# A change to a kernel

A Trainium2 kernel in Tile for eight cores. Each change is traced through the code before it is run; then its result is given, and at the end why.

## The inputs

From the reference program:

~~~python
D_MODEL = 1024
BATCH = 1
SEQ = 2048
DEPTH = 2
DEC_BATCH = 1
DEC_SEQ = 512
PAST_LEN = 128
N_MIXERS = 2
EPS = 1e-6
N_MEM = 256
MEM_HEADS = 4
MEM_HDIM = 64
MEM_WIDTH = MEM_HEADS * MEM_HDIM
MLA_HEADS = 12
QK_NOPE = 64
QK_ROPE = 32
QK_HEAD = QK_NOPE + QK_ROPE
V_HEAD = 64
Q_LORA = 384
KV_LORA = 256
MLA_WIDTH = MLA_HEADS * V_HEAD
ROPE_BASE = 10000.0
Q_BLOCK = 128
CHUNK = 128
SG_GROUPS = 8
SG_WIDTH = 768
SG_GDIM = SG_WIDTH // SG_GROUPS
BRANCH = MLA_WIDTH + MEM_WIDTH
IN_A = Q_LORA + KV_LORA + QK_ROPE + MEM_WIDTH + BRANCH
IN_B = 2 * SG_WIDTH + MEM_WIDTH + BRANCH
N_A = (DEPTH + 1) // 2
N_B = DEPTH // 2
kernel_name = 'hybrid_mla_sgu_memory_encoder'
_drawn_inputs = setup_float32
def setup_float32(seed: int = 0) -> dict:
    key = jax.random.key(0)
    ks = jax.random.split(key, 22)
    f = jnp.float32
    def nrm(k, shape, scale):
        return jax.random.normal(k, shape, f) * scale
    def gain(k, shape):
        return 1.0 + 0.02 * jax.random.normal(k, shape, f)
    return {
        'x_prompt': nrm(ks[0], (BATCH, SEQ, D_MODEL), 1.0),
        'x_sample': nrm(ks[1], (DEC_BATCH, DEC_SEQ, D_MODEL), 1.0),
        'mem_prompt': nrm(ks[2], (BATCH, N_MEM, D_MODEL), 1.0),
        'mem_sample': nrm(ks[3], (DEC_BATCH, N_MEM, D_MODEL), 1.0),
        'ln_g': gain(ks[4], (DEPTH, D_MODEL)),
        'w_in_a': nrm(ks[5], (N_A, D_MODEL, IN_A), D_MODEL ** -0.5),
        'a_qlat_g': gain(ks[6], (N_A, Q_LORA)),
        'a_kvlat_g': gain(ks[7], (N_A, KV_LORA)),
        'a_w_uq': nrm(ks[8], (N_A, Q_LORA, MLA_HEADS * QK_HEAD), Q_LORA ** -0.5),
        'a_w_ukv': nrm(ks[9], (N_A, KV_LORA, MLA_HEADS * (QK_NOPE + V_HEAD)), KV_LORA ** -0.5),
        'a_q_norm_g': gain(ks[10], (N_A, QK_HEAD)),
        'a_k_norm_g': gain(ks[11], (N_A, QK_HEAD)),
        'w_in_b': nrm(ks[12], (N_B, D_MODEL, IN_B), D_MODEL ** -0.5),
        'b_v_norm_g': gain(ks[13], (N_B, SG_WIDTH)),
        'b_w_s': nrm(ks[14], (N_B, SG_GROUPS, CHUNK, CHUNK), CHUNK ** -0.5),
        'b_bias': 1.0 + 0.1 * jax.random.normal(ks[15], (N_B, SG_GROUPS, CHUNK), f),
        'mem_norm_g': gain(ks[16], (DEPTH, D_MODEL)),
        'w_mem_kv': nrm(ks[17], (DEPTH, D_MODEL, 2 * MEM_WIDTH), D_MODEL ** -0.5),
        'mem_q_norm_g': gain(ks[18], (DEPTH, MEM_HDIM)),
        'mem_k_norm_g': gain(ks[19], (DEPTH, MEM_HDIM)),
        'w_out': nrm(ks[20], (DEPTH, BRANCH, D_MODEL), BRANCH ** -0.5),
    }
def setup_float32(seed=0):
    import zlib
    import numpy as np
    out = dict(_drawn_inputs(seed))
    spreads = {}
    factors = {'ln_g': 4.082,
     'a_qlat_g': 8.0,
     'a_kvlat_g': 8.0,
     'a_q_norm_g': 8.0,
     'a_k_norm_g': 8.0,
     'b_v_norm_g': 8.0,
     'mem_norm_g': 8.0,
     'mem_q_norm_g': 8.0,
     'mem_k_norm_g': 8.0}
    for name, (base, spread) in spreads.items():
        noise = np.random.default_rng([zlib.crc32(name.encode()), seed]).standard_normal(out[name].shape)
        drawn = base * np.exp(spread * noise) if base else spread * noise
        out[name] = __import__('jax').numpy.asarray(drawn.astype(out[name].dtype))
    for name, factor in factors.items():
        out[name] = (out[name] * factor).astype(out[name].dtype)
    return out
def setup_inputs():
    return {k: jnp.asarray(v).astype(jnp.bfloat16) for k, v in setup_float32(0).items()}
~~~

## The kernel

This version passes the check below. Parts that the changes do not touch are left out, as marked.

~~~python
import numpy as np
import concourse.bass as bass
import concourse.tile as tile
from concourse import mybir
ACT = mybir.ActivationFunctionType
ALU = mybir.AluOpType
AX = mybir.AxisListType
F32 = mybir.dt.float32
F16 = mybir.dt.float16
BF16 = mybir.dt.bfloat16
EPS = 1e-6
NT = 3
GROUP = [list(range(8))]
PKA, PKB, PQA, PQB, PW = 0, 256, 512, 768, 896
SKA, SKB, SQA, SQB, SW = 0, 128, 256, 384, 512
ALL8 = ("core_a", "core_b", "hbm")
def input_shard_spec():
    return {
        "x_prompt": (None, ALL8, None),
        "x_sample": (None, ("core_a", "core_b"), None),
        "mem_prompt": (None, ALL8, None),
        "mem_sample": (None, ALL8, None),
    }
def _rope_tables():
    inv = 1.0 / (10000.0 ** (np.arange(0, 32, 2, dtype=np.float32) / np.float32(32)))
    ang = np.arange(2048, dtype=np.float32)[:, None] * inv[None, :].astype(np.float32)
    c, s = np.cos(ang), np.sin(ang)
    return np.concatenate([c, c, s, -s], axis=1).astype(np.float32)
def kernel(tc, ins, outs):
    nc = tc.nc
    pe, act, dve, pool, sp = nc.tensor, nc.scalar, nc.vector, nc.gpsimd, nc.sync
    from contextlib import ExitStack
    with ExitStack() as top:
        cst = top.enter_context(tc.tile_pool(name="cst", bufs=1))
        wrk = top.enter_context(tc.tile_pool(name="wrk", bufs=2))
        per = top.enter_context(tc.tile_pool(name="per", bufs=1))
# ... lines 37 to 45 left out
        def ps_one(name, dt=F32, shape=(128, 512)):
            return ps[0].tile(list(shape), dt, name=name, tag="mm", bufs=6)
        def ps_tr(name, dt=F16, shape=(128, 8, 128)):
            return ps[0].tile(list(shape), dt, name=name, tag="tr", bufs=1 if ps[2] == "psum2" else 2)
        def ps_st(name):
            return ps[0].tile([128, 512], F32, name=name, tag="st", bufs=3)
        def ps_s(name):
            return ps[0].tile([128, 512], F32, name=name, tag="S", bufs=2)
# ... lines 54 to 69 stand in the diff
        a1c = a1.__enter__()
        p1a = tc.tile_pool(name="p1a", bufs=1, side="right")
        p1ac = p1a.__enter__()
        p1 = tc.tile_pool(name="p1b", bufs=1, side="right")
        p1c = p1.__enter__()
        x_in = per.tile([128, NT, 1024], BF16, name="x_in")
        for t in range(2):
            sp.dma_start(out=x_in[:, t, :], in_=ins["x_prompt"][0, t * 128:(t + 1) * 128, :])
        sp.dma_start(out=x_in[:, 2, :], in_=ins["x_sample"][0, :, :])
        pid = pool.partition_id()
        tab = p1c.tile([128, NT, 64], F32, name="tab")
# ... lines 81 to 83 left out
        vr = cst.tile([64, 128], BF16, name="vr")
        vr2 = cst.tile([64, 128], BF16, name="vr2")
        gq_r = p1c.tile([128, 96], BF16, name="gq_r")
        gk_r = p1c.tile([128, 96], BF16, name="gk_r")
        dve.memset(vr[:], 1.0)
        dve.memset(vr2[:], 1.0)
        act.dma_start(out=vr[0:16, :], in_=ins["ln_g"].rearrange("l (k p) -> (l k) p", p=128))
        act.dma_start(out=vr[32:35, :], in_=ins["a_qlat_g"].rearrange("l (k p) -> (l k) p", p=128))
        act.dma_start(out=vr[35:37, :], in_=ins["a_kvlat_g"].rearrange("l (k p) -> (l k) p", p=128))
        pool.dma_start(out=gq_r[:], in_=ins["a_q_norm_g"][0:1, :].to_broadcast([128, 96]))
        pool.dma_start(out=gk_r[:], in_=ins["a_k_norm_g"][0:1, :].to_broadcast([128, 96]))
        pool.dma_start(out=vr2[37:38, 0:96], in_=ins["a_q_norm_g"][:, :])
        pool.dma_start(out=vr2[38:39, 0:96], in_=ins["a_k_norm_g"][:, :])
        pool.dma_start(out=vr2[16:32, :], in_=ins["mem_norm_g"].rearrange("l (k p) -> (l k) p", p=128))
        for half in range(2):
            pool.dma_start(out=vr2[39:41, half * 64:(half + 1) * 64], in_=ins["mem_q_norm_g"][:, :])
            pool.dma_start(out=vr2[41:43, half * 64:(half + 1) * 64], in_=ins["mem_k_norm_g"][:, :])
        def wload(pool_, src, kt, n0, n1, name, eng=sp, parts=1):
            t = pool_.tile([128, kt, n1 - n0], BF16, name=name)
            v = src.rearrange("(k p) n -> p k n", p=128)
            step = kt // parts
            for i in range(parts):
# ... lines 106 to 127 stand in the diff
        dve.tensor_copy(vc[:], vps[:])
        lng = [vc[:, l * 8:(l + 1) * 8] for l in range(2)]
        latg = vc[:, 32:37]
        mhalf = cst.tile([128, 16], F32, name="mhalf")
        pool.memset(mhalf[:], -0.5)
        def rsqrt(out, mean, eps_done=False):
            n, f = mean.partition_size(), mean.free_size()
            if not eps_done:
                me = wrk.tile([128, f], F32, name="me", bufs=3)
                pool.tensor_scalar_add(me[0:n, :], mean, EPS)
                mean = me[0:n, :]
            pool.tensor_tensor(out=out, in0=mean, in1=mhalf[0:n, 0:f], op=ALU.pow)
        epsc = cst.tile([128, 1], F32, name="epsc")
        dve.memset(epsc[:], EPS)
        def act_rsqrt(out, ss, scale, bias):
            act.activation(out, ss, ACT.Sqrt, scale=scale, bias=bias)
            dve.reciprocal(out, out)
        def bc(ap, axis, n):
            u = ap.unsqueeze(axis)
# ... lines 147 to 179 stand in the diff
        dve.scalar_tensor_tensor(out=tv[1], in0=tv[0], scalar=96 ** -0.5, in1=bc(gq_r[:, 64:96], 1, 2 * NT),
                                 op0=ALU.mult, op1=ALU.mult)
        dve.tensor_tensor(out=tv[2], in0=tv[0], in1=bc(gk_r[:, 64:96], 1, 2 * NT), op=ALU.mult)
        STp = p1c.tile([96, 8, PW], F16, name="STp")
        STs = p1c.tile([96, 8, SW], F16, name="STs")
        SVp = p1c.tile([128, 8, 4, 65], F16, name="SVp")
        SVs = p1c.tile([128, 8, 2, 65], F16, name="SVs")
        pool.memset(SVp[:, :, :, 64:65], 2.0)
        pool.memset(SVs[:, :, :, 64:65], 2.0)
        kr = p1c.tile([128, NT, 32], F32, name="kr")
        kss = p1c.tile([128, NT], F32, name="kss")
        latT = p1c.tile([128, 5, NT * 128], F16, name="latT")
        def rope_apply(eng, out, x, tabt, heads, tmp_name):
            p_c = p1c.tile([128, heads, 32], F32, name=tmp_name + "c", bufs=2)
            p_s = p1c.tile([128, heads, 32], F32, name=tmp_name + "s", bufs=2)
            eng.tensor_tensor(out=p_c[:], in0=x, in1=bc(tabt[:, 0:32], 1, heads), op=ALU.mult)
# ... lines 196 to 203 stand in the diff
                lt = hA[:, k, t * 128:(t + 1) * 128]
                pe.matmul(plk[:, 0:288], lt, w_lat[:, k, 384:672], start=(k == 0), stop=(k == 7))
                pe.matmul(plq[:, 0:384], lt, w_lat[:, k, 0:384], start=(k == 0), stop=(k == 7))
            sq = wrk.tile([128, 1024], F16, name="sq", bufs=2)
            ms = wrk.tile([128, 2], F32, name="ms2", bufs=3)
            act.activation(sq[:, 384:640], plk[:, 0:256], ACT.Square, scale=256 ** -0.5, accum_out=ms[:, 1:2])
            act.activation(sq[:, 0:384], plq[:, 0:384], ACT.Square, scale=384 ** -0.5, accum_out=ms[:, 0:1])
            act.activation(sq[:, 640:672], plk[:, 256:288], ACT.Square, scale=96 ** -0.5, accum_out=kss[:, t:t + 1])
# ... lines 212 to 221 stand in the diff
            dve.tensor_tensor(out=latT[:, :, t * 128:(t + 1) * 128], in0=pt[:, 0:5, :], in1=bc(latg, 2, 128), op=ALU.mult)
        def qkv_gen(t):
            tsl = slice(t * 128, (t + 1) * 128)
            ST, SV = (STp, SVp) if t < 2 else (STs, SVs)
            o = t * 128 if t < 2 else 0
            KA, KB, QA, QB = (PKA + o, PKB + o, PQA + o, PQB) if t < 2 else (SKA, SKB, SQA, SQB)
            s2 = ST[:].rearrange("p (j u) c -> p j u c", u=2)
            kT = p1c.tile([128, 12, 96], F16, name="kR", bufs=2)
            ss = wrk.tile([128, 12], F32, name="kssh", bufs=2)
            rk = wrk.tile([128, 12], F32, name="rk12", bufs=2)
            qR = p1c.tile([128, 12, 96], F16, name="qR", bufs=2)
            qss = wrk.tile([128, 12], F32, name="qssh", bufs=2)
            rq = wrk.tile([128, 12], F32, name="rq12", bufs=2)
            qn = p1c.tile([128, 12, 32], F32, name="qn", bufs=2)
            for c in range(3):
                c4 = slice(c * 4, (c + 1) * 4)
                kp = ps_one("kvp")
                for k in range(2):
                    pe.matmul(kp[:], latT[:, 3 + k, tsl], w_ukv[:, k, c * 512:(c + 1) * 512], start=(k == 0), stop=(k == 1))
                kv = kp[:].rearrange("p (h d) -> p h d", d=128)
                sq = wrk.tile([128, 4, 64], F32, name="sqk", bufs=3)
                act.activation(sq[:], kv[:, :, 0:64], ACT.Square)
                dve.tensor_reduce(out=ss[:, c4], in_=sq[:], axis=AX.X, op=ALU.add)
                act_rsqrt(rk[:, c4], ss[:, c4], 1.0 / 96, kss[:, t:t + 1])
                if c < 2:
                    act.copy(SV[:, c4, t if t < 2 else 0, 0:64], kv[:, :, 64:128])
                else:
                    v8 = SV[:].rearrange("p (j u) s d -> p j u s d", u=2)
                    for u in range(2):
                        act.copy(v8[:, :, u, 2 + t if t < 2 else 1, 0:64], kv[:, :, 64:128])
# ... lines 252 to 271 stand in the diff
                pe.transpose(pk[0:96, h, :], kT[:, h, :], ident[:])
            dve.tensor_copy(ST[:, :, KA:KA + 128], pk[0:96, :, :])
            pk2 = ps_tr("kTp2")
            for h in range(4):
# ... lines 276 to 281 stand in the diff
            act.activation(ST[:, :, QA:QA + 128], pq[0:96, :, :], ACT.Copy, scale=gvec[:])
            pq2 = ps_tr("qTp2")
            for h in range(4):
                pe.transpose(pq2[0:96, h, :], qR[:, 8 + h, :], ident[:])
            for u in range(2):
                if t == 2 or u == t:
                    dve.tensor_scalar_mul(s2[:, :, u, QB:QB + 128], pq2[0:96, 0:4, :], gvec[:])
        def interleave(*gens):
            gens = list(gens)
            while gens:
                for g in list(gens):
                    if next(g, "end") == "end":
                        gens.remove(g)
        def exchange(RT, ST, RV, SV):
            with tc.collective(replica_groups=GROUP, shared_outs=[RT[0:96], RV[:]], sems=2) as cc:
                inc = cc.remote_dma_broadcast_einops(RT[0:96], ST[:], remote_sem=cc.sems[0], rearrange="R d S c -> S d R c")
# ... lines 298 to 346 stand in the diff
            i1 = cc.remote_dma_broadcast_einops(KM[:], KMs[:], remote_sem=cc.sems[0], repeat="R p c -> S p R c")
            i2 = cc.remote_dma_broadcast_einops(vbuf[:], VMs[:], remote_sem=cc.sems[1], repeat="R p c -> S R p c")
            cc.wait_inc(cc.sems[0], i1, acquire=[KM[:]])
            cc.wait_inc(cc.sems[1], i2, acquire=[vbuf[:]])
        VM = per.tile([128, 2, 2, 512], F16, name="VM")
        for s in range(2):
            for c in range(2):
                for r in range(4):
                    sp.dma_start(out=VM[r * 32:(r + 1) * 32, s, c, :], in_=vbuf[c * 4 + r, s * 32:(s + 1) * 32, :])
        p1.__exit__(None, None, None)
# ... lines 357 to 383 stand in the diff
            for pr in range(2):
                pe.transpose(qpt[:, pr, :], qm[:, t, pr * 128:(pr + 1) * 128], ident[:])
            qT = wrk.tile([128, 2, 128], F16, name="qmTs", bufs=3)
            dve.tensor_copy(qT[:], qpt[:, 0:2, :])
            yield
            sc = [ps_one("mS")[:].rearrange("p (a k) -> p a k", a=2) for _ in range(2)]
            for h in range(4):
                a, b = h // 2, h % 2
# ... lines 392 to 394 left out
            for b in range(2):
                dve.tensor_reduce(out=nm[:].rearrange("p (a b) -> p a b", a=2)[:, :, b], in_=sc[b], axis=AX.X, op=ALU.max, negate=True)
            P = wrk.tile([128, 4, 256], F16, name="mP", bufs=2)
            sm = wrk.tile([128, 4], F32, name="msum", bufs=3)
            for h in range(4):
                act.activation(P[:, h, :], sc[h % 2][:, h // 2, :], ACT.Exp, bias=nm[:, h:h + 1], accum_out=sm[:, h:h + 1])
            rc = wrk.tile([128, 4], F32, name="mrc", bufs=3)
            dve.reciprocal(rc[:], sm[:])
            yield
            ptp = ps_tr("mPT")
            for h in range(4):
                for c in range(2):
                    pe.transpose(ptp[:, h * 2 + c, :], P[:, h, c * 128:(c + 1) * 128], ident[:])
            PTm = wrk.tile([128, 8, 128], F16, name="mPTs", bufs=2)
            dve.tensor_copy(PTm[:], ptp[:])
            yield
            op = ps_one("mO")
# ... lines 412 to 416 left out
            dve.tensor_tensor(out=om[:], in0=op[:, 0:256].rearrange("p (h d) -> p h d", d=64), in1=bc(rc[:], 2, 64), op=ALU.mult)
            dve.scalar_tensor_tensor(out=og, in0=om[:].rearrange("p h d -> p (h d)"), scalar=0.5, in1=gs, op0=ALU.mult, op1=ALU.mult)
        OSp = apc.tile([128, 8, 3, 64], F16, name="OSp")
        OSs = apc.tile([128, 8, 2, 64], F16, name="OSs")
        zer = cst.tile([128, 128], F16, name="zer")
        pool.memset(zer[:], 0.0)
        mpads = []
        for i in range(2):
            mpd = apc.tile([128, 4, 128], F16, name=f"mpad{i}")
            pool.memset(mpd[:], 0.0)
            mpads.append(mpd)
# ... lines 428 to 430 left out
        for hd in range(2):
            kb = PKA if hd == 0 else PKB
            for b in range(4 if hd == 0 else 2):
                B = Blk()
                keys = [(R, t) for R in range(8) for t in range(2)]
                B.kT = [RTp[0:97, R, kb + t * 128:kb + (t + 1) * 128] for R, t in keys]
                B.v = [RVp[:, R, hd * 2 + t, :] for R, t in keys]
                B.kchunks = [RTp[0:96, 2 * c:2 * c + 2, kb:kb + 256] for c in range(4)]
                if hd == 0:
                    B.q = RTp[:, 2 * b:2 * b + 2, PQA:PQA + 256].rearrange("p r (t c) -> p r t c", t=2)
                    B.qt = [RTp[0:96, 2 * b + i // 2, PQA + (i % 2) * 128:PQA + (i % 2 + 1) * 128] for i in range(4)]
                    B.out = [(OSp[:, 2 * b + r, 0:2, :], slice(2 * r, 2 * r + 2)) for r in range(2)]
                else:
                    B.q = RTp[:, 4 * b:4 * b + 4, PQB:PQB + 128]
                    B.qt = [RTp[0:96, 4 * b + i, PQB:PQB + 128] for i in range(4)]
                    B.out = [(OSp[:, 4 * b:4 * b + 4, 2, :], slice(0, 4))]
                blocks.append(B)
        for hd in range(2):
# ... lines 449 to 451 left out
            B.kT = [RTs[0:97, R, kb:kb + 128] for R in (0, 2, 4, 6)]
            B.v = [RVs[:, R, hd, :] for R in (0, 2, 4, 6)]
            B.kchunks = [RTs[0:96, 0:8:2, kb:kb + 128]]
            B.q = RTs[:, 0:8:2, qb:qb + 128]
            B.qt = [RTs[0:96, 2 * i, qb:qb + 128] for i in range(4)]
            o = OSs[:].rearrange("p (j u) s d -> p j u s d", u=2)
            B.out = [(o[:, :, u, hd, :], slice(0, 4)) for u in range(2)]
            blocks.append(B)
        psum_phase("psum2")
        parts = {}
        pend = []
        def s_item(bi, i, c):
            B = blocks[bi]
            n = len(B.kchunks)
            if i == 0 and c == 0:
                parts[bi] = wrk.tile([128, 4, 4], F32, name="part", bufs=3)
            part, mpd = parts[bi], mpads[bi % 2]
            sp_ = ps_s("S")
            pe.matmul(sp_[:], B.qt[i], B.kchunks[c], start=True, stop=True)
            dve.tensor_reduce(out=part[:, i, c:c + 1], in_=sp_[:], axis=AX.X, op=ALU.max)
            if i == 3 and c == n - 1:
                if n > 1:
                    dve.tensor_reduce(out=mpd[:, :, 96], in_=part[:, :, 0:n], axis=AX.X, op=ALU.max)
                else:
                    dve.tensor_copy(mpd[:, :, 96:97], part[:, :, 0:1])
                pend.append([2, bi])
        def finish_max(force=False):
# ... lines 479 to 485 left out
            mt = ps_tr("mT", F16, (128, 4, 128))
            for k in range(4):
                pe.transpose(mt[:, k, :], mpd[:, k, :], ident[:])
# ... lines 489 to 492 left out
        def st_item(bi, kt):
            B = blocks[bi]
            st = ps_st("st")
            pe.matmul(st[:], B.kT[kt], B.q[0:97], start=True, stop=True)
            act.activation(PTs[bi % 2][:, kt, :], st[:], ACT.Exp)
        pvs = {}
        def pv_item(bi, kt):
            B = blocks[bi]
            nk = len(B.kT)
            if kt == 0:
                pvs[bi] = ps_pv("pv", (128, 4, 65))
                pe.matmul(pvs[bi][:].rearrange("p a b -> p (a b)"), zer[:], RVp[:, 0, 0:4, :].rearrange("p a b -> p (a b)"),
# ... lines 505 to 509 left out
            if kt == nk - 1:
                rc = wrk.tile([128, 4], F32, name="pvrc", bufs=2)
                dve.reciprocal(rc[:], pv[:, :, 64])
                for dst, sl in B.out:
                    n = sl.stop - sl.start
                    dve.tensor_tensor(out=dst, in0=pv[:, sl, 0:64], in1=bc(rc[:, sl], 2, 64), op=ALU.mult)
        s_stream = [(bi, i, c) for bi, B in enumerate(blocks) for i in range(4) for c in range(len(B.kchunks))]
        p_stream = [(bi, kt) for bi, B in enumerate(blocks) for kt in range(len(B.kT))]
# ... lines 518 to 533 stand in the diff
        w_b = p3c.tile([128, 8, 2816], BF16, name="w_b")
        wsr = p3c.tile([128, 8, 128], BF16, name="wsr")
        sp.dma_start(out=wsr[:], in_=ins["b_w_s"][0].rearrange("g t s -> t g s"))
        sp.dma_start(out=w_o[0][:], in_=ins["w_out"][0].rearrange("(k p) n -> p k n", p=128))
        wbv = ins["w_in_b"][0].rearrange("(k p) n -> p k n", p=128)
        for i in range(4):
            sp.dma_start(out=w_b[:, 2 * i:2 * i + 2, :], in_=wbv[:, 2 * i:2 * i + 2, :])
        og = p3c.tile([128, NT, 1024], F16, name="og")
# ... lines 542 to 544 left out
        pool.dma_start(out=bia[:], in_=ins["b_bias"][0])
        gv_r = p3c.tile([128, 768], BF16, name="gv_r")
        pool.dma_start(out=gv_r[:], in_=ins["b_v_norm_g"][0:1, :].to_broadcast([128, 768]))
        sel = p3c.tile([8, 768], BF16, name="sel")
        pool.memset(sel[:], 1.0)
        pool.affine_select(out=sel[:], in_=sel[:], pattern=[[1, 768]], compare_op=ALU.is_ge, fill=0.0, base=0, channel_multiplier=-96)
        pool.affine_select(out=sel[:], in_=sel[:], pattern=[[-1, 768]], compare_op=ALU.is_ge, fill=0.0, base=95, channel_multiplier=96)
# ... lines 552 to 556 left out
        with tc.manual_schedule(engines=MS):
# ... lines 558 to 570 left out
        after = tc.manual_schedule(engines={mybir.EngineType.PE})
        after.__enter__()
        interleave(*[mem_attn(0, t, og[:, t, 768:1024], gsA[:, t, 768:1024]) for t in range(NT)])
        wpt = ps_tr("wsTp", BF16)
        for g in range(8):
            pe.transpose(wpt[:, g, :], wsr[:, g, :], identb[:])
# ... lines 577 to 579 left out
        fin = top.enter_context(tc.tile_pool(name="fin", bufs=1, reuse_waits="tile"))
        def out_T(og_t):
            pt = ps_tr("oT")
            for k in range(8):
                pe.transpose(pt[:, k, :], og_t[:, k * 128:(k + 1) * 128], ident[:])
            oT = fin.tile([128, 8, 128], F16, name="oT", bufs=2)
            act.copy(oT[:, 0:4], pt[:, 0:4])
            dve.tensor_copy(oT[:, 4:8], pt[:, 4:8])
            return oT
        def out_mm(oT, w, n):
            yp = ps_one("yp")
# ... lines 591 to 593 left out
        x1 = fin.tile([128, NT, 1024], F32, name="x1")
        hB = fin.tile([128, 8, NT * 128], F16, name="hB")
        u, v, gs, vn, ug, ob, yo, FT = {}, {}, {}, {}, {}, {}, {}, {}
        def a_out(t):
            o3 = og[:, t, 0:768].rearrange("p (h d) -> p h d", d=64)
            g3 = gsA[:, t, 0:768].rearrange("p (h d) -> p h d", d=64)
            a = ORp[:, :, t, :] if t < 2 else ORs[:, :, 0, :]
            b = ORp[:, t::2, 2, :] if t < 2 else ORs[:, 0::2, 1, :]
            dve.tensor_tensor(out=o3[:, 0:8, :], in0=a, in1=g3[:, 0:8, :], op=ALU.mult)
            dve.tensor_tensor(out=o3[:, 8:12, :], in0=b, in1=g3[:, 8:12, :], op=ALU.mult)
            oT = out_T(og[:, t, :])
            yield
            sq = wrk.tile([128, 1024], F16, name="sq", bufs=2)
            ms = wrk.tile([128, 2], F32, name="ms2", bufs=3)
            for n in range(2):
                ns = slice(n * 512, (n + 1) * 512)
                yp = out_mm(oT, w_o[0], n)
                dve.tensor_tensor(out=x1[:, t, ns], in0=yp[:], in1=x_in[:, t, ns], op=ALU.add)
                act.activation(sq[:, ns], x1[:, t, ns], ACT.Square, scale=1.0 / 32.0, accum_out=ms[:, n:n + 1])
                yield
            me1 = wrk.tile([128, 1], F32, name="me1", bufs=3)
            dve.scalar_tensor_tensor(out=me1[:], in0=ms[:, 0:1], scalar=EPS, in1=ms[:, 1:2], op0=ALU.add, op1=ALU.add)
            rs = wrk.tile([128, 1], F32, name="rs", bufs=3)
            rsqrt(rs[:], me1[:], True)
            xs = wrk.tile([128, 1024], F16, name="xs", bufs=2)
            dve.tensor_scalar_mul(xs[:], x1[:, t, :], rs[:])
            pt = ps_tr("lnT")
            for k in range(8):
                pe.transpose(pt[:, k, :], xs[:, k * 128:(k + 1) * 128], ident[:])
            dve.tensor_tensor(out=hB[:, :, t * 128:(t + 1) * 128], in0=pt[:], in1=bc(lng[1], 2, 128), op=ALU.mult)
        def b_in(t):
            tsl = slice(t * 128, (t + 1) * 128)
            u[t] = fin.tile([128, 768], F16, name="u", bufs=2)
            v[t] = fin.tile([128, 768], F16, name="v", bufs=2)
            gs[t] = fin.tile([128, 1024], F16, name="gsB", bufs=2)
# ... lines 629 to 631 left out
            def up(which, c, dst):
                p = ps_one("up")
                for k in range(8):
                    pe.matmul(p[:, 0:384], hB[:, k, tsl], w_b[:, k, which * 768 + c * 384:which * 768 + (c + 1) * 384],
                              start=(k == 0), stop=(k == 7))
                act.activation(dst[:, c * 384:(c + 1) * 384], p[:, 0:384], ACT.Gelu_apprx_tanh)
            qmem_chunk(hB, t, w_b, 1536)
            yield
            up(1, 0, v[t])
            yield
            m = mem_attn(1, t, ob[t][:, 768:1024], gs[t][:, 768:1024])
            next(m)
            up(1, 1, v[t])
            sq = wrk.tile([128, 1024], F16, name="sq", bufs=2)
            ms = wrk.tile([128, 1], F32, name="ms", bufs=3)
            act.activation(sq[:, 0:768], v[t][:], ACT.Square, scale=768 ** -0.5, accum_out=ms[:])
            rs = wrk.tile([128, 1], F32, name="rs", bufs=3)
            rsqrt(rs[:], ms[:])
            dve.scalar_tensor_tensor(out=vn[t][:], in0=v[t][:], scalar=rs[:], in1=gv_r[:], op0=ALU.mult, op1=ALU.mult)
            yield
            next(m)
            gate_chunk(hB, t, w_b, 1792 + 512, gs[t][:, 512:1024])
            yield
            gate_chunk(hB, t, w_b, 1792, gs[t][:, 0:512])
            next(m)
            yield
            up(0, 0, u[t])
            next(m, None)
            yield
            up(0, 1, u[t])
            for c in range(2):
                cs = slice(c * 384, (c + 1) * 384)
                dve.scalar_tensor_tensor(out=ug[t][:, cs], in0=u[t][:, cs], scalar=0.5, in1=gs[t][:, cs], op0=ALU.mult, op1=ALU.mult)
        def b_out(t):
            for hh in range(2):
                mx = ps_one("mx")
# ... lines 668 to 673 left out
                dve.tensor_tensor(out=ob[t][:, cs], in0=mx[:, 0:384], in1=ug[t][:, cs], op=ALU.mult)
            yield
            oT = out_T(ob[t])
            yield
            yo[t] = fin.tile([128, 1024], BF16, name="yo", tag="yo", bufs=2)
            for n in range(2):
                ns = slice(n * 512, (n + 1) * 512)
                yp = out_mm(oT, w_o[1], n)
                dve.tensor_tensor(out=yo[t][:, ns], in0=yp[:], in1=x1[:, t, ns], op=ALU.add)
                if n == 0:
                    yield
# ... lines 685 to 688 left out
            if t < 2:
                o = outs[0][0].rearrange("(r t p) c -> t p r c", r=8, t=2)
                sp.dma_start(out=o[t], in_=FT[t][:])
            else:
                o = outs[1][0].rearrange("(j p) c -> p j c", p=128)
                sp.dma_start(out=o, in_=FT[t][:, 0::2, :])
        def load_wo1():
            w_o.append(p3c.tile([128, 8, 1024], BF16, name="w_o1", tag="w_o", bufs=1))
            sp.dma_start(out=w_o[1][:], in_=ins["w_out"][1].rearrange("(k p) n -> p k n", p=128))
        A = [a_out(t) for t in range(NT)]
        Bi = [b_in(t) for t in range(NT)]
        Bo = [b_out(t) for t in range(NT)]
# ... lines 701 to 704 left out
        for g in order:
            if g == "w":
                load_wo1()
            else:
                next(g, None)
        for g in A + Bi + Bo:
            assert next(g, "end") == "end"
        after.__exit__(None, None, None)
~~~

## The check

Each version is built for the chip and then run in the instruction-level simulator with its race detector on. The run must end, and the outputs must be finite and agree with the reference within bounds. A version can fail by a data race, a semaphore race, a deadlock, NaN or inf, wrong values, a read of memory that it has not written, or a refusal by the build. The simulator fills memory that was never written with NaN and refuses most reads of bytes that still belong to an earlier tile. Tile gives a tile its slot at its first write; tiles of one tag take their slots in the order in which the code first writes them, while other ready work may be reordered; a deadlock over slots is found when the kernel is built.

## Change 1, to the kernel above

~~~diff
--- before.py
+++ after.py
@@ -54,16 +54,11 @@
         def ps_pv(name, shape=(128, 512)):
             return ps[0].tile(list(shape), F32, name=name, tag="pv", bufs=2)
         act.preload_act_table_set("sqrt_and_others")
-        ident32 = wrk.tile([128, 256], F32, name="sqk", tag="sqk", bufs=3)[:, 0:128]
         ident = cst.tile([128, 128], F16, name="ident")
         identb = cst.tile([128, 128], BF16, name="identb")
-        pool.memset(ident32, 1.0)
-        pool.affine_select(
-            out=ident32, in_=ident32, pattern=[[-1, 128]], compare_op=ALU.is_equal,
-            fill=0.0, base=0, channel_multiplier=1,
-        )
-        dve.tensor_copy(ident[:], ident32)
-        dve.tensor_copy(identb[:], ident32)
+        eye = nc.inline_tensor(np.eye(128, dtype=np.float16), name="eye")
+        act.dma_start(out=ident[:], in_=eye[:, :])
+        dve.tensor_copy(identb[:], ident[:])
         rope = nc.inline_tensor(_rope_tables(), name="rope_tab")
         neg = nc.inline_tensor(np.full((1, 8 * 512), -1.0, dtype=np.float16), name="neg_ones")
         a1 = tc.tile_pool(name="attn1", bufs=1)
@@ -106,22 +101,12 @@
                 eng.dma_start(out=t[:, i * step:(i + 1) * step, :], in_=v[:, i * step:(i + 1) * step, n0:n1])
             return t
         w_lat = wload(p1c, ins["w_in_a"][0], 8, 0, 672, "w_lat", parts=4)
-        w_ukv = wload(p1c, ins["a_w_ukv"][0], 2, 0, 1536, "w_ukv")
-        w_uq = wload(p1c, ins["a_w_uq"][0], 3, 0, 1152, "w_uq")
-        mem = p1ac.tile([64, 1024], BF16, name="mem")
-        sp.dma_start(out=mem[0:32, :], in_=ins["mem_prompt"][0])
-        sp.dma_start(out=mem[32:64, :], in_=ins["mem_sample"][0])
-        w_ga = wload(p1ac, ins["w_in_a"][0], 8, 672, 1952, "w_ga", parts=2)
-        w_mkv = []
-        for l in range(2):
-            w_mkv.append(p1ac.tile([128, 8, 512], BF16, name=f"w_mkv{l}", tag="w_mkv", bufs=1))
-            sp.dma_start(out=w_mkv[l][:], in_=ins["w_mem_kv"][l].rearrange("(k p) n -> p k n", p=128))
+        w_ukv = wload(p1c, ins["a_w_ukv"][0], 2, 0, 1536, "w_ukv", parts=2)
+        w_uq = wload(p1c, ins["a_w_uq"][0], 3, 0, 1152, "w_uq", parts=3)
         RTp = a1c.tile([128, 8, PW], F16, name="RTp")
         RTs = a1c.tile([128, 8, SW], F16, name="RTs")
         RVp = a1c.tile([128, 8, 4, 65], F16, name="RVp")
         RVs = a1c.tile([128, 8, 2, 65], F16, name="RVs")
-        sp.dma_start(out=RTp[96:97, :, 0:512], in_=neg[:, :].rearrange("o (r c) -> o r c", r=8))
-        sp.dma_start(out=RTs[96:97, :, 0:256], in_=neg[:, 0:2048].rearrange("o (r c) -> o r c", r=8))
         vps = ps_tr("vps", BF16, (128, 64))
         pe.transpose(vps[:], vr[:], identb[0:64, 0:64])
         vc = cst.tile([128, 64], BF16, name="vc")
@@ -147,33 +132,44 @@
             shp = list(u.shape)
             shp[axis] = n
             return u.to_broadcast(shp)
-        def ln_transpose(xt, g8, hT, t, on_act=False):
+        hA = p1ac.tile([128, 8, NT * 128], F16, name="hA")
+        xsA, last_sq = [], None
+        for t in range(NT):
             sq = wrk.tile([128, 1024], F16, name="sq", bufs=2)
             ms = wrk.tile([128, 1], F32, name="ms", bufs=3)
-            act.activation(sq[:], xt, ACT.Square, scale=1.0 / 32.0, accum_out=ms[:])
+            last_sq = act.activation(sq[:], x_in[:, t, :], ACT.Square, scale=1.0 / 32.0, accum_out=ms[:])
             rs = wrk.tile([128, 1], F32, name="rs", bufs=3)
-            if on_act:
-                act_rsqrt(rs[:], ms[:], 1.0, epsc[:])
-            else:
-                rsqrt(rs[:], ms[:])
-            xs = wrk.tile([128, 1024], F16, name="xs", bufs=2)
-            dve.tensor_scalar_mul(xs[:], xt, rs[:])
+            act_rsqrt(rs[:], ms[:], 1.0, epsc[:])
+            xs = p1c.tile([128, 1024], F16, name="xsA", bufs=3)
+            dve.tensor_scalar_mul(xs[:], x_in[:, t, :], rs[:])
+            xsA.append(xs)
+        def ln_T(t):
             pt = ps_tr("lnT")
             for k in range(8):
-                pe.transpose(pt[:, k, :], xs[:, k * 128:(k + 1) * 128], ident[:])
-            dve.tensor_tensor(out=hT[:, :, t * 128:(t + 1) * 128], in0=pt[:], in1=bc(g8, 2, 128), op=ALU.mult)
-        hA = p1ac.tile([128, 8, NT * 128], F16, name="hA")
-        for t in range(NT):
-            ln_transpose(x_in[:, t, :], lng[0], hA, t, True)
-        vps2 = ps_tr("vps2", BF16, (128, 64))
-        pe.transpose(vps2[:], vr2[:], identb[0:64, 0:64])
+                pe.transpose(pt[:, k, :], xsA[t][:, k * 128:(k + 1) * 128], ident[:])
+            dve.tensor_tensor(out=hA[:, :, t * 128:(t + 1) * 128], in0=pt[:], in1=bc(lng[0], 2, 128), op=ALU.mult)
+        mem = p1ac.tile([64, 1024], BF16, name="mem")
+        w_mkv = [p1ac.tile([128, 8, 512], BF16, name=f"w_mkv{l}") for l in range(2)]
+        with tc.issue_after(last_sq.ins if hasattr(last_sq, "ins") else last_sq):
+            act.dma_start(out=mem[0:32, :], in_=ins["mem_prompt"][0])
+            act.dma_start(out=mem[32:64, :], in_=ins["mem_sample"][0])
+            for l in range(2):
+                act.dma_start(out=w_mkv[l][:], in_=ins["w_mem_kv"][l].rearrange("(k p) n -> p k n", p=128))
+            w_ga = wload(p1ac, ins["w_in_a"][0], 8, 672, 1952, "w_ga", eng=act, parts=2)
+            act.dma_start(out=RTp[96:97, :, 0:512], in_=neg[:, :].rearrange("o (r c) -> o r c", r=8))
+            act.dma_start(out=RTs[96:97, :, 0:256], in_=neg[:, 0:2048].rearrange("o (r c) -> o r c", r=8))
         vc2 = cst.tile([128, 64], BF16, name="vc2")
-        dve.tensor_copy(vc2[:], vps2[:])
         mng = [vc2[:, 16 + l * 8:16 + (l + 1) * 8] for l in range(2)]
         gvec = p1c.tile([96, 1], F32, name="gvec")
         dve.memset(gvec[:], 1.0)
-        dve.scalar_tensor_tensor(out=gvec[0:64, :], in0=vc2[0:64, 37:38], scalar=96 ** -0.5, in1=vc2[0:64, 38:39],
-                                 op0=ALU.mult, op1=ALU.mult)
+        def vec2():
+            vps2 = ps_tr("vps2", BF16, (128, 64))
+            pe.transpose(vps2[:], vr2[:], identb[0:64, 0:64])
+            dve.tensor_copy(vc2[:], vps2[:])
+            dve.scalar_tensor_tensor(out=mg[:], in0=vc2[:, 39:41], scalar=0.125, in1=vc2[:, 41:43], op0=ALU.mult, op1=ALU.mult)
+            dve.scalar_tensor_tensor(out=gvec[0:64, :], in0=vc2[0:64, 37:38], scalar=96 ** -0.5, in1=vc2[0:64, 38:39],
+                                     op0=ALU.mult, op1=ALU.mult)
+        mg = cst.tile([128, 2], F32, name="mg")
         tabq = p1c.tile([128, NT, 64], F32, name="tabq")
         tabk = p1c.tile([128, NT, 64], F32, name="tabk")
         tv = [a[:].rearrange("p t (h d) -> p (t h) d", h=2) for a in (tab, tabq, tabk)]
@@ -196,8 +192,7 @@
             eng.tensor_tensor(out=p_s[:], in0=x, in1=bc(tabt[:, 32:64], 1, heads), op=ALU.mult)
             eng.tensor_tensor(out=out[:, :, 0:16], in0=p_c[:, :, 0:16], in1=p_s[:, :, 16:32], op=ALU.add)
             eng.tensor_tensor(out=out[:, :, 16:32], in0=p_c[:, :, 16:32], in1=p_s[:, :, 0:16], op=ALU.add)
-        last_qkv = [None]
-        def latents(t):
+        def lat_mm(t):
             plq = ps_one("platq")
             plk = ps_one("platk")
             for k in range(8):
@@ -212,10 +207,12 @@
             dve.tensor_scalar_add(kss[:, t:t + 1], kss[:, t:t + 1], EPS)
             rs = wrk.tile([128, 2], F32, name="rs2", bufs=3)
             act_rsqrt(rs[:], ms[:], 1.0, epsc[:])
-            lat = p1c.tile([128, 640], F16, name="lat", bufs=2)
+            lat = p1c.tile([128, 640], F16, name="lat", bufs=3)
             act.activation(lat[:, 384:640], plk[:, 0:256], ACT.Copy, scale=rs[:, 1:2])
             act.activation(lat[:, 0:384], plq[:, 0:384], ACT.Copy, scale=rs[:, 0:1])
             rope_apply(dve, kr[:, t:t + 1, :], plk[:, 256:288].unsqueeze(1), tabk[:, t, :], 1, "rk")
+            return lat
+        def lat_T(t, lat):
             pt = ps_tr("latTp")
             for k in (3, 4, 0, 1, 2):
                 pe.transpose(pt[:, k, :], lat[:, k * 128:(k + 1) * 128], ident[:])
@@ -252,20 +249,20 @@
                 dve.tensor_tensor(out=kT[:, c4, 0:64], in0=kv[:, :, 0:64], in1=bc(rk[:, c4], 2, 64), op=ALU.mult)
                 qp = ps_one("qp")
                 for k in range(3):
-                    last_qkv[0] = pe.matmul(qp[:, 0:384], latT[:, k, tsl], w_uq[:, k, c * 384:(c + 1) * 384], start=(k == 0), stop=(k == 2))
+                    pe.matmul(qp[:, 0:384], latT[:, k, tsl], w_uq[:, k, c * 384:(c + 1) * 384], start=(k == 0), stop=(k == 2))
                 qv = qp[:, 0:384].rearrange("p (h d) -> p h d", d=96)
-                sq = p1c.tile([128, 4, 96], F32, name="sqq", bufs=3)
+                sq = p1c.tile([128, 4, 96], F32, name="sqq", bufs=2)
                 act.activation(sq[:], qv, ACT.Square)
                 dve.tensor_reduce(out=qss[:, c4], in_=sq[:], axis=AX.X, op=ALU.add)
                 act_rsqrt(rq[:, c4], qss[:, c4], 1.0 / 96, epsc[:])
                 dve.tensor_tensor(out=qR[:, c4, 0:64], in0=qv[:, :, 0:64], in1=bc(rq[:, c4], 2, 64), op=ALU.mult)
                 dve.tensor_tensor(out=qn[:, c4], in0=qv[:, :, 64:96], in1=bc(rq[:, c4], 2, 32), op=ALU.mult)
                 if c == 1:
-                    rope_apply(pool, qR[:, 0:8, 64:96], qn[:, 0:8], tabq[:, t, :], 8, "rqA")
+                    rope_apply(pool if t < 2 else dve, qR[:, 0:8, 64:96], qn[:, 0:8], tabq[:, t, :], 8, "rqA")
                 elif c == 2:
                     rope_apply(dve, qR[:, 8:12, 64:96], qn[:, 8:12], tabq[:, t, :], 4, "rqB")
                 yield
-            pool.tensor_tensor(out=kT[:, :, 64:96], in0=kr[:, t:t + 1, :].to_broadcast([128, 12, 32]),
+            (pool if t < 2 else dve).tensor_tensor(out=kT[:, :, 64:96], in0=kr[:, t:t + 1, :].to_broadcast([128, 12, 32]),
                                in1=bc(rk[:], 2, 32), op=ALU.mult)
             pk = ps_tr("kTp")
             for h in range(8):
@@ -276,6 +273,7 @@
                 pe.transpose(pk2[0:96, h, :], kT[:, 8 + h, :], ident[:])
             for u in range(2):
                 act.copy(s2[:, :, u, KB:KB + 128], pk2[0:96, 0:4, :])
+            yield
             pq = ps_tr("qTp")
             for h in range(8):
                 pe.transpose(pq[0:96, h, :], qR[:, h, :], ident[:])
@@ -298,49 +296,86 @@
                 inc2 = cc.remote_dma_broadcast_einops(RV[:], SV[:], remote_sem=cc.sems[1], rearrange="R p S t d -> S p R t d")
                 cc.wait_inc(cc.sems[0], inc, acquire=[RT[0:96]])
                 cc.wait_inc(cc.sems[1], inc2, acquire=[RV[:]])
-        for t in range(2):
-            latents(t)
-        interleave(qkv_gen(0), qkv_gen(1))
-        exchange(RTp, STp, RVp, SVp)
-        latents(2)
-        interleave(qkv_gen(2))
-        exchange(RTs, STs, RVs, SVs)
-        mg = cst.tile([128, 2], F32, name="mg")
-        dve.scalar_tensor_tensor(out=mg[:], in0=vc2[:, 39:41], scalar=0.125, in1=vc2[:, 41:43], op0=ALU.mult, op1=ALU.mult)
-        msq = wrk.tile([128, 1024], F16, name="sq", bufs=2)
-        mms = wrk.tile([128, 1], F32, name="ms", bufs=3)
-        act.activation(msq[0:64, :], mem[:], ACT.Square, scale=1.0 / 32.0, accum_out=mms[0:64, :])
-        mrs = wrk.tile([128, 1], F32, name="rs", bufs=3)
-        rsqrt(mrs[0:64, :], mms[0:64, :])
-        mxs = wrk.tile([128, 1024], F16, name="xs", bufs=2)
-        dve.tensor_scalar_mul(mxs[0:64, :], mem[:], mrs[0:64, :])
-        mpt = ps_tr("memT")
-        for k in range(8):
-            pe.transpose(mpt[:, k, 0:64], mxs[0:64, k * 128:(k + 1) * 128], ident[0:64, 0:64])
-        mT = p1ac.tile([128, 2, 8, 64], F16, name="mT")
-        for l in range(2):
-            dve.tensor_tensor(out=mT[:, l], in0=mpt[:, :, 0:64], in1=bc(mng[l], 2, 64), op=ALU.mult)
         KMs = p1ac.tile([128, 256], F16, name="KMs")
         VMs = p1ac.tile([64, 512], F16, name="VMs")
-        for l in range(2):
-            mp = ps_one("memkv")
+        def mem_gen():
+            msq = wrk.tile([128, 1024], F16, name="sq", bufs=2)
+            mms = wrk.tile([128, 1], F32, name="ms", bufs=3)
+            act.activation(msq[0:64, :], mem[:], ACT.Square, scale=1.0 / 32.0, accum_out=mms[0:64, :])
+            mrs = wrk.tile([128, 1], F32, name="rs", bufs=3)
+            act_rsqrt(mrs[0:64, :], mms[0:64, :], 1.0, epsc[0:64, :])
+            mxs = wrk.tile([128, 1024], F16, name="xs", bufs=2)
+            dve.tensor_scalar_mul(mxs[0:64, :], mem[:], mrs[0:64, :])
+            mpt = ps_tr("memT")
             for k in range(8):
-                pe.matmul(mp[0:64, :], mT[:, l, k, :], w_mkv[l][:, k, :], start=(k == 0), stop=(k == 7))
-            kv = mp[0:64, 0:256].rearrange("p (h d) -> p h d", d=64)
+                pe.transpose(mpt[:, k, 0:64], mxs[0:64, k * 128:(k + 1) * 128], ident[0:64, 0:64])
+            mT = p1ac.tile([128, 2, 8, 64], F16, name="mT")
+            for l in range(2):
+                dve.tensor_tensor(out=mT[:, l], in0=mpt[:, :, 0:64], in1=bc(mng[l], 2, 64), op=ALU.mult)
+            yield
+            kns = []
+            for l in range(2):
+                mp = ps_one("memkv")
+                for k in range(8):
+                    pe.matmul(mp[0:64, :], mT[:, l, k, :], w_mkv[l][:, k, :], start=(k == 0), stop=(k == 7))
+                kv = mp[0:64, 0:256].rearrange("p (h d) -> p h d", d=64)
+                sq = wrk.tile([128, 4, 64], F32, name="sqk", bufs=3)
+                act.activation(sq[0:64], kv, ACT.Square, scale=0.125)
+                s4 = wrk.tile([128, 4], F32, name="s4", bufs=3)
+                dve.tensor_reduce(out=s4[0:64], in_=sq[0:64], axis=AX.X, op=ALU.add)
+                r4 = wrk.tile([128, 4], F32, name="r4", bufs=3)
+                act_rsqrt(r4[0:64], s4[0:64], 1.0, epsc[0:64, :])
+                kn = wrk.tile([64, 4, 64], F16, name="kn", bufs=2)
+                dve.tensor_tensor(out=kn[:], in0=kv, in1=bc(r4[0:64], 2, 64), op=ALU.mult)
+                act.copy(VMs[:, l * 256:(l + 1) * 256], mp[0:64, 256:512])
+                kns.append(kn)
+                yield
+            for l in range(2):
+                kpt = ps_tr("kmT")
+                knf = kns[l][:].rearrange("p h d -> p (h d)")
+                for pr in range(2):
+                    pe.transpose(kpt[:, pr, 0:64], knf[:, pr * 128:(pr + 1) * 128], ident[0:64, 0:64])
+                dve.tensor_scalar_mul(KMs[:, l * 128:(l + 1) * 128].rearrange("p (r c) -> p r c", r=2), kpt[:, 0:2, 0:64], mg[:, l:l + 1])
+        def gate_chunk(hT, t, w, c0, gs, alloc=None):
+            gp = (alloc or ps_one)("gp")
+            for k in range(8):
+                pe.matmul(gp[:], hT[:, k, t * 128:(t + 1) * 128], w[:, k, c0:c0 + 512], start=(k == 0), stop=(k == 7))
+            th = wrk.tile([128, 512], F16, name="th", bufs=2)
+            act.activation(th[:], gp[:], ACT.Tanh, scale=0.5)
+            dve.scalar_tensor_tensor(out=gs, in0=th[:], scalar=1.0, in1=gp[:], op0=ALU.add, op1=ALU.mult)
+        def qmem_chunk(hT, t, w, c0, on_act=False):
+            qp = ps_one("qmp")
+            for k in range(8):
+                pe.matmul(qp[:, 0:256], hT[:, k, t * 128:(t + 1) * 128], w[:, k, c0:c0 + 256], start=(k == 0), stop=(k == 7))
+            v = qp[:, 0:256].rearrange("p (h d) -> p h d", d=64)
             sq = wrk.tile([128, 4, 64], F32, name="sqk", bufs=3)
-            act.activation(sq[0:64], kv, ACT.Square, scale=0.125)
-            s4 = wrk.tile([128, 4], F32, name="s4", bufs=2)
-            dve.tensor_reduce(out=s4[0:64], in_=sq[0:64], axis=AX.X, op=ALU.add)
-            r4 = wrk.tile([128, 4], F32, name="r4", bufs=2)
-            rsqrt(r4[0:64], s4[0:64])
-            kn = wrk.tile([64, 4, 64], F16, name="kn", bufs=2)
-            dve.tensor_tensor(out=kn[:], in0=kv, in1=bc(r4[0:64], 2, 64), op=ALU.mult)
-            act.copy(VMs[:, l * 256:(l + 1) * 256], mp[0:64, 256:512])
-            kpt = ps_tr("kmT")
-            knf = kn[:].rearrange("p h d -> p (h d)")
-            for pr in range(2):
-                pe.transpose(kpt[:, pr, 0:64], knf[:, pr * 128:(pr + 1) * 128], ident[0:64, 0:64])
-            dve.tensor_scalar_mul(KMs[:, l * 128:(l + 1) * 128].rearrange("p (r c) -> p r c", r=2), kpt[:, 0:2, 0:64], mg[:, l:l + 1])
+            act.activation(sq[:], v, ACT.Square, scale=0.125)
+            s4 = wrk.tile([128, 4], F32, name="s4", bufs=3)
+            dve.tensor_reduce(out=s4[:], in_=sq[:], axis=AX.X, op=ALU.add)
+            r4 = wrk.tile([128, 4], F32, name="r4", bufs=3)
+            if on_act:
+                act_rsqrt(r4[:], s4[:], 1.0, epsc[:])
+            else:
+                rsqrt(r4[:], s4[:])
+            dve.tensor_tensor(out=qm[:, t, :].rearrange("p (h d) -> p h d", d=64), in0=v, in1=bc(r4[:], 2, 64), op=ALU.mult)
+        gsA = per.tile([128, NT, 1024], F16, name="gsA")
+        qm = per.tile([128, NT, 256], F16, name="qm")
+        lats = {}
+        QK = [qkv_gen(t) for t in range(NT)]
+        MG = mem_gen()
+        def lat(t):
+            lats[t] = lat_mm(t)
+        def do_latT(t):
+            lat_T(t, lats[t])
+        def qk(t):
+            next(QK[t], None)
+        with tc.manual_schedule(engines={mybir.EngineType.PE}):
+            ln_T(0), ln_T(1), lat(0), ln_T(2), lat(1)
+            do_latT(0), qk(0), do_latT(1), qk(0), qk(1), lat(2), qk(0), qk(1), vec2(), qk(0), qk(1), do_latT(2), qk(0), qk(1), qk(1)
+            exchange(RTp, STp, RVp, SVp)
+            qk(2), next(MG), qk(2), next(MG), qk(2), next(MG), qmem_chunk(hA, 0, w_ga, 0, True), qk(2)
+            next(MG, None), qmem_chunk(hA, 1, w_ga, 0, True), qk(2), qmem_chunk(hA, 2, w_ga, 0, True)
+            exchange(RTs, STs, RVs, SVs)
         KM = per.tile([128, 8, 256], F16, name="KM")
         vbuf = nc.dram_tensor("vmem_gather", [8, 64, 512], F16)
         with tc.collective(replica_groups=GROUP, shared_outs=[KM[:], vbuf[:]], sems=2) as cc:
@@ -357,27 +392,6 @@
         ap_ = tc.tile_pool(name="attn2", bufs=1, reuse_waits="tile")
         apc = ap_.__enter__()
         PTs = [apc.tile([128, 16, 512], F16, name=f"PT{i}") for i in range(2)]
-        gsA = per.tile([128, NT, 1024], F16, name="gsA")
-        qm = per.tile([128, NT, 256], F16, name="qm")
-        def gate_chunk(hT, t, w, c0, gs, alloc=None):
-            gp = (alloc or ps_one)("gp")
-            for k in range(8):
-                pe.matmul(gp[:], hT[:, k, t * 128:(t + 1) * 128], w[:, k, c0:c0 + 512], start=(k == 0), stop=(k == 7))
-            th = wrk.tile([128, 512], F16, name="th", bufs=2)
-            act.activation(th[:], gp[:], ACT.Tanh, scale=0.5)
-            dve.scalar_tensor_tensor(out=gs, in0=th[:], scalar=1.0, in1=gp[:], op0=ALU.add, op1=ALU.mult)
-        def qmem_chunk(hT, t, w, c0, alloc=None):
-            qp = (alloc or ps_one)("qmp")
-            for k in range(8):
-                pe.matmul(qp[:, 0:256], hT[:, k, t * 128:(t + 1) * 128], w[:, k, c0:c0 + 256], start=(k == 0), stop=(k == 7))
-            v = qp[:, 0:256].rearrange("p (h d) -> p h d", d=64)
-            sq = wrk.tile([128, 4, 64], F32, name="sqk", bufs=3)
-            act.activation(sq[:], v, ACT.Square, scale=0.125)
-            s4 = wrk.tile([128, 4], F32, name="s4", bufs=2)
-            dve.tensor_reduce(out=s4[:], in_=sq[:], axis=AX.X, op=ALU.add)
-            r4 = wrk.tile([128, 4], F32, name="r4", bufs=2)
-            rsqrt(r4[:], s4[:])
-            dve.tensor_tensor(out=qm[:, t, :].rearrange("p (h d) -> p h d", d=64), in0=v, in1=bc(r4[:], 2, 64), op=ALU.mult)
         def mem_attn(l, t, og, gs):
             s = 0 if t < 2 else 1
             qpt = ps_tr("qmT")
@@ -518,16 +532,13 @@
         LEAD, AHEAD = 22, 2
         MS = {mybir.EngineType.PE, mybir.EngineType.Activation, mybir.EngineType.DVE}
         with tc.manual_schedule(engines=MS):
-            fill = [(t, c) for t in range(NT) for c in range(3)]
+            fill = [(t, c) for t in range(NT) for c in range(1, 3)]
             for n in range(LEAD):
                 s_item(*s_stream[n])
                 finish_max()
-                if n % 2 == 1 and fill:
+                if n % 3 == 2 and fill:
                     t, c = fill.pop(0)
-                    if c == 0:
-                        qmem_chunk(hA, t, w_ga, 0, ps_pv)
-                    else:
-                        gate_chunk(hA, t, w_ga, c * 512 - 256, gsA[:, t, (c - 1) * 512:c * 512], ps_pv)
+                    gate_chunk(hA, t, w_ga, c * 512 - 256, gsA[:, t, (c - 1) * 512:c * 512], ps_pv)
         p1a.__exit__(None, None, None)
         p3c = top.enter_context(tc.tile_pool(name="p3", bufs=1, side="right", reuse_waits="tile"))
         w_o = [p3c.tile([128, 8, 1024], BF16, name="w_o", tag="w_o", bufs=1)]
~~~

### Trace

1. Hunks in diff order.
 - Hunk 1: `ident` now comes by ACT DMA from an fp16 inline `eye`. `identb` is copied from it, and the `ident32` scratch under tag `sqk` goes.
 - Hunk 2: `w_ukv` loads in 2 parts and `w_uq` in 3. `mem`, `w_ga`, `w_mkv` and the two -1 row loads leave this place.
 - Hunk 3: `ln_transpose` splits into squares plus `ln_T`, with a new `xsA` of 3 slots in `p1c`. The two `w_mkv` tiles no longer share one slot. The loads return on ACT under `tc.issue_after`. `vec2()` holds the `vc2`, `mg` and `gvec` writes.
 - Hunks 4 and 5: `latents` becomes `lat_mm` and `lat_T`; `lat` goes to 3 slots.
 - Hunks 6 and 7: `sqq` goes from 3 slots to 2, the t=2 rope and kT work moves to DVE, and one more `yield` is added.
 - Hunk 8: `mem_gen`, the moved `gate_chunk` and `qmem_chunk`, early `gsA` and `qm`, and an explicit PE order with both exchanges inside.
 - Hunks 9 and 10: the old definitions go, and `fill` keeps only gate chunks.

2. Identity. `eye` is fp16 128×128 and `ident` is F16 [128,128], so the HWDGE copy casts nothing. `dve.tensor_copy(identb[:], ident[:])` precedes the `vps` transpose in code and Tile orders the read after the write. The later readers of `ident` are ordered the same way.

3. Part loads. With kt=2 and parts=2 the step is 1, covering rows 0 and 1. With kt=3 and parts=3 the step is 1, covering 0, 1 and 2. For `w_ga`, kt=8 and parts=2 give 0:4 and 4:8. Every byte is written.

4. Is any vector read before its writer? `vec2` writes `vc2`, `mg` and `gvec[0:64]`; `gvec` was set to 1.0 before. The order line runs `lat(2), qk(0), qk(1), vec2(), qk(0), ...`. The first `gvec` read is in the fifth step of `qk(0)`, after `do_latT(2)`. `mng` is read in `mem_gen`, later still. `mg` is bound before `vec2` is called. This closes.

5. Generator counts. `qkv_gen` yields after c=0, 1, 2 and after the kT part, so it takes five calls.
 - qk(0): one after `do_latT(0)`, one after `do_latT(1)`, one after `lat(2)`, one after `vec2()`, one after `do_latT(2)`, which is five.
 - qk(1): after the second qk(0), after the third, after the fourth, then two at the end, which is five.
 - qk(2): three among the `next(MG)` calls, then one after each of the first two `qmem_chunk` calls, which is five.
 - `mem_gen` yields once, then twice in its loop, and finishes on the fourth `next`.
 All ST and SV columns are written before each exchange.

6. Could the fixed PE order deadlock on slots? `xsA` has 3 tiles in 3 slots, and `lat` has 3 tiles in 3. `kR` and `qR` have 2 slots, and the t=2 tiles are requested after both earlier generators end. `kns` keeps two `kn` tiles in 2 slots. `sqq` tiles are read by one reduce right after the Square, so 2 slots only serialize. `mm` tiles are evacuated in the step that fills them, and `tr` tiles likewise. No earlier tile waits for a later PE instruction that needs its slot, so no cycle shows.

7. ACT loads. `last_sq` is the Square for t=2. It depends on `x_in` alone, and the block's DMAs do not feed it. The -1 rows land in partition 96, while the exchange acquires `RT[0:96]`. They do not overlap, and the score matmuls reading rows 0:97 depend on both.

8. Operands. The t=2 additions on DVE have SBUF inputs starting at partition 0, so the different-quadrant hazard is absent. `act_rsqrt(mrs[0:64], ...)` uses `epsc[0:64]`, already set. GpSimd gets no PSUM operand: `qn` and `kr` are SBUF.

9. Fill. For n from 0 to 21, `n % 3 == 2` occurs at 2, 5, 8, 11, 14, 17 and 20, seven times for six entries. The columns are 256:768 and 768:1280 of `w_ga`'s 1280. `qm` for t=0, 1, 2 is written before the second exchange. All readers have writers.

10. Space, since growth is large. `w_mkv` adds 8192 B per partition, `xsA` 3×2048 = 6144 and the third `lat` 1280; `sqq` gives back 1536. The net is +14080 B, plus 64 for the extra `s4` and `r4`. Does it fit while `p1a` and `p1` stand beside `cst`, `wrk`, `per` and `a1`?
 - p1: tables 2304, gains 384, gvec 32, `w_lat` 10752, `w_ukv` 6144, `w_uq` 6912, STp 14336, STs 8192, SVp 4160, SVs 2080, kr 384, kss 32, latT 3840, lat 3840, xsA 6144, kR 4608, qR 4608, qn 3072, sqq 3072, rope scratch 512+4096+2048. Sum 91552.
 - p1a: hA 6144, mem 2048, w_mkv 16384, w_ga 20480, mT 2048, KMs 512, VMs 1024. Sum 48640.
 - a1: 14336+8192+4160+2080 = 28768.
 - per: x_in 6144, gsA 6144, qm 1536, KM 4096, VM 4096. Sum 22016.
 - wrk: sqk 3072, sq 4096, xs 4096, kn 1024, th 2048, qmTs 1536, mP 4096, mPTs 4096, and about 1824 of small tags. Sum 25888, without the left-out `om`.
 - cst: about 1664.

11. The total is 218528 B. The Trainium skill's SBUF page gives 224 KiB active less 16 KiB descriptor scratch, about 208 KiB or 212992 B. The sum exceeds that by 5536 B before the left-out tags. The earlier version totals 204384 B by the same count and fits, with roughly 8 KiB or less spare, which agrees with its single `w_mkv` slot.

12. Could the tags be disjoint in time? `wrk` and `per` stay open to the end and sit below `a1`, so their later tags (mP, mPTs, VM) hold room during phase one if a pool's region is reserved whole. Granting slots at first write does not by itself shrink a pool's region. If space were claimed only when tiles are live, taking off VM, mP, mPTs, qmTs and th leaves about 202.7 KB, which would fit. The cut of `sqq` to 2 slots shows space was being trimmed, though whether far enough cannot be settled beyond the sum.

13. Weighing. Data flow, ordering, counts and slot cycles all close. The one fault found is the SBUF total in the first phase, about 5.4 KiB over the usable size. It would be met when pools are placed at build, before anything runs. The forecast is a build refusal for space, with real doubt over how the pools are laid out.

Verdict before the run: the build refuses it (chance of passing: 45 in 100).

### Result

The version was refused by the build.

~~~text
ValueError: Not enough space for pool "p1b" with 89.40625 kb per partition, max_allocated=0 in MemoryType.SB. There was 80.84375 kb per partition left
Pool allocated at kernel.py:92
~~~

## Trying a fix

Steps 10 and 11 found this fault. The message's 89.40625 kb is step 10's 91552 B for `p1b`; 80.84375 kb is the 82784 B left, so 8768 B are missing: step 11's 5536 B plus 3232 B, likely left-out tags. The repair must shrink `p1b` that much.

~~~diff
--- before.py
+++ after.py
@@ -134,5 +134,5 @@
             return u.to_broadcast(shp)
         hA = p1ac.tile([128, 8, NT * 128], F16, name="hA")
-        xsA, last_sq = [], None
+        rsA, last_sq = [], None
         for t in range(NT):
             sq = wrk.tile([128, 1024], F16, name="sq", bufs=2)
@@ -141,11 +141,11 @@
             rs = wrk.tile([128, 1], F32, name="rs", bufs=3)
             act_rsqrt(rs[:], ms[:], 1.0, epsc[:])
-            xs = p1c.tile([128, 1024], F16, name="xsA", bufs=3)
-            dve.tensor_scalar_mul(xs[:], x_in[:, t, :], rs[:])
-            xsA.append(xs)
+            rsA.append(rs)
         def ln_T(t):
+            xs = wrk.tile([128, 1024], F16, name="xs", bufs=2)
+            dve.tensor_scalar_mul(xs[:], x_in[:, t, :], rsA[t][:])
             pt = ps_tr("lnT")
             for k in range(8):
-                pe.transpose(pt[:, k, :], xsA[t][:, k * 128:(k + 1) * 128], ident[:])
+                pe.transpose(pt[:, k, :], xs[:, k * 128:(k + 1) * 128], ident[:])
             dve.tensor_tensor(out=hA[:, :, t * 128:(t + 1) * 128], in0=pt[:], in1=bc(lng[0], 2, 128), op=ALU.mult)
         mem = p1ac.tile([64, 1024], BF16, name="mem")
@@ -208,5 +208,5 @@
             rs = wrk.tile([128, 2], F32, name="rs2", bufs=3)
             act_rsqrt(rs[:], ms[:], 1.0, epsc[:])
-            lat = p1c.tile([128, 640], F16, name="lat", bufs=3)
+            lat = p1c.tile([128, 640], F16, name="lat", bufs=2)
             act.activation(lat[:, 384:640], plk[:, 0:256], ACT.Copy, scale=rs[:, 1:2])
             act.activation(lat[:, 0:384], plq[:, 0:384], ACT.Copy, scale=rs[:, 0:1])
@@ -252,5 +252,5 @@
                     pe.matmul(qp[:, 0:384], latT[:, k, tsl], w_uq[:, k, c * 384:(c + 1) * 384], start=(k == 0), stop=(k == 2))
                 qv = qp[:, 0:384].rearrange("p (h d) -> p h d", d=96)
-                sq = p1c.tile([128, 4, 96], F32, name="sqq", bufs=2)
+                sq = p1c.tile([128, 4, 96], F32, name="sqq", bufs=1)
                 act.activation(sq[:], qv, ACT.Square)
                 dve.tensor_reduce(out=qss[:, c4], in_=sq[:], axis=AX.X, op=ALU.add)
~~~

Using the existing `xs` slots in `wrk` frees 6144 B, one `lat` slot 1280 and one `sqq` slot 1536: 8960 B, so `p1b` needs 82592 B of 82784. Three `rs` slots hold the three scales, and each reused slot's readers precede its next writer in code. The spare is only 192 B. A later pool could miss the 64 B that `s4` and `r4` added, and a scheduling or data fault may have been hidden; most of the doubt lies there. Chance of passing: 76 in 100.

The patched version passed the check.

The pass confirms that 8960 B off `p1b` suffices and that later pools and slots hold; the patched version was not run on a chip. It cures the fault for the check. "The repair must shrink `p1b`" is false: space freed in `p1a` or `wrk` also counts, for example at `w_mkv`. Each Square into `sqq` now waits for the previous reduce, and the third scaled `xs` for `ln_T(0)`. The 3232 B remark guesses at left-out lines.

## Why change 1 failed

The rule is in the message: a pool needs its whole per-partition size free at once, beside every pool still open. By the printed shapes the kernel before the change asked 85664 B for `p1b` with 91040 B left. Those 5376 B of spare protected it; the change added 5888 B to `p1b` and took 8256 B from the room through `p1a` and `wrk`.

On a chip. The build refuses this version, so no program exists and nothing reaches a chip.

The trace in hindsight. Steps 10 and 11 decided it, by the real cause: the `p1` sum in step 10 is exact to the byte.

Step 13 is false in its amount, "about 5.4 KiB over the usable size"; the true shortfall is 8.5625 KiB. The rest lies outside `p1b`; the left-out `om` is a likely part of it, and step 11 says that its total leaves such tags out.

Step 7 is too narrow in "depends on `x_in` alone": the Square for t=2 writes the third `sq` tile of a tag with two slots, so it also follows the Square for t=0. Its conclusion, that the block's DMAs do not feed it, stands.

Step 12 left open how a pool is laid out. The message settles it: the request is the pool's full sum, not the tiles live at one time. The closures of steps 2 to 9 agree with the pass of the patched version, which has no `xsA` and fewer `lat` and `sqq` slots than step 6 counts.

To carry over. When a change splits a shared tag into separate tiles and adds slots in pools that are open together, add each pool's whole size, every tag times its slots, and compare the sum with what the other open pools leave.
